# A change to a kernel

A Trainium2 kernel in Tile for eight cores. Each change is traced through the code before it is run; then its result is given, and at the end why.

## The inputs

From the reference program:

~~~python
D_MODEL = 1024
BATCH = 1
SEQ = 2048
DEPTH = 1
MIX_WIDTH = D_MODEL
ATT_WIDTH = MIX_WIDTH // 2
RWKV_WIDTH = MIX_WIDTH - ATT_WIDTH
HD_ATT = 64
H_ATT = ATT_WIDTH // HD_ATT
HD_RWKV = 64
H_RWKV = RWKV_WIDTH // HD_RWKV
Q_LORA = 256
KV_LATENT = 128
IDX_HEADS = 8
IDX_DIM = 64
TOPK_MAX = 256
Q_BLOCK = 128
NUM_BUCKETS = 32
MAX_DISTANCE = 128
DECAY_LORA = 64
AAA_LORA = 64
GATE_LORA = 160
GN_EPS = 64e-5
ATT_COLS = Q_LORA + KV_LATENT + IDX_DIM + IDX_HEADS
RWKV_COLS = 3 * RWKV_WIDTH + DECAY_LORA + AAA_LORA + GATE_LORA
IN_COLS = ATT_COLS + RWKV_COLS
D_FF = -(-8 * D_MODEL // 768) * 256
NORM_EPS = 1e-6
kernel_name = "hybrid_dsa_rwkv7_sandwich_adaln"
~~~

The reference program's inputs, by name, type and shape, before any split over the cores:

~~~text
x: bfloat16 [1, 2048, 1024]
c: bfloat16 [1, 1024]
rel_bias: bfloat16 [32, 8]
ada_w: bfloat16 [1, 1024, 6144]
ada_b: bfloat16 [1, 6144]
mix_pre_norm: bfloat16 [1, 1024]
mix_post_norm: bfloat16 [1, 1024]
ffn_pre_norm: bfloat16 [1, 1024]
ffn_post_norm: bfloat16 [1, 1024]
w_in: bfloat16 [1, 1024, 2280]
q_norm: bfloat16 [1, 256]
w_uq: bfloat16 [1, 256, 8, 64]
w_idx_q: bfloat16 [1, 256, 8, 64]
kv_norm: bfloat16 [1, 128]
idx_k_norm: bfloat16 [1, 64]
w_uk: bfloat16 [1, 8, 128, 64]
w_uv: bfloat16 [1, 8, 128, 64]
mu_shift: bfloat16 [1, 1824]
w0: bfloat16 [1, 512]
w_decay_up: bfloat16 [1, 64, 512]
a0: bfloat16 [1, 512]
w_aaa_up: bfloat16 [1, 64, 512]
w_gate_up: bfloat16 [1, 160, 512]
k_k: bfloat16 [1, 512]
k_a: bfloat16 [1, 512]
r_k: bfloat16 [1, 8, 64]
ln_x_gain: bfloat16 [1, 512]
ln_x_bias: bfloat16 [1, 512]
w_out: bfloat16 [1, 1024, 1024]
w_ffn_gate: bfloat16 [1, 1024, 2816]
w_ffn_up: bfloat16 [1, 1024, 2816]
w_ffn_down: bfloat16 [1, 2816, 1024]
~~~

## The kernel

This version passes the check below. Parts that the changes do not touch are left out, as marked.

~~~python
import contextlib
import ml_dtypes
import numpy as np
import concourse.bass as bass
import concourse.tile as tile
from concourse import mybir
from concourse.kernels.custom_comms.mesh import tile_mesh_allgather_device, tile_mesh_alltoall_device
F32 = mybir.dt.float32
BF = mybir.dt.bfloat16
FH = mybir.dt.float16
FR = mybir.dt.float32r
AF = mybir.ActivationFunctionType
OP = mybir.AluOpType
AX = mybir.AxisListType
GROUPS = [list(range(8))]
ALL8 = ("core_a", "core_b", "hbm")
NBIS = 13
DFF = 2816
NFT = DFF // 128
def input_shard_spec():
    return {"ada_w": (None, None, ALL8), "ada_b": (None, ALL8)}
def _t5_bucket(rel):
    nf = np.maximum(rel, 1).astype(np.float32)
    large = 16 + (np.log(nf / np.float32(16)) / np.float32(np.log(8.0)) * np.float32(16)).astype(np.int32)
    return np.where(rel < 16, rel, np.minimum(large, 31))
def _consts():
    p = np.arange(128)
# ... lines 28 to 37 left out
    D = np.zeros((128, 8, 128))
# ... lines 39 to 42 left out
    E = np.zeros((128, 16))
    E[p, p % 16] = 1
    cols["E"] = E
    F = np.zeros((128, 8))
# ... lines 47 to 54 left out
    cols["sel"] = sel.reshape(128, 128)
    cols["ones"] = np.ones((128, 128))
    off, n = {}, 0
    for k, v in cols.items():
        off[k] = (n, v.shape[1])
        n += v.shape[1]
    arr = np.concatenate(list(cols.values()), 1).astype(np.float32)
    return arr, off
class Arena:
    def __init__(self, pool, base, size):
        self.pool, self.cur, self.end, self.tags = pool, base, base + size, {}
    def __call__(self, shape, dt, name, tag=None, bufs=1, size=0):
        tag = tag or name
        if tag not in self.tags:
            n = mybir.dt.size(dt)
            for d in shape[1:]:
                n *= d
            n = max(size, (n + 31) // 32 * 32)
            self.tags[tag] = self.cur, bufs
            self.cur += n * bufs
            assert self.cur <= self.end, (name, self.cur, self.end)
        off, bufs = self.tags[tag]
        return self.pool.tile(shape, dt, name=name, tag=tag, bufs=bufs, offset=off)
def kernel(tc, ins, outs):
    with contextlib.ExitStack() as es:
        _kernel(tc, ins, outs, es)
def _kernel(tc, ins, outs, es):
    nc = tc.nc
    pid = nc.sync.partition_id()
    V, S, G, PE = nc.vector, nc.scalar, nc.gpsimd, nc.tensor
    dma = nc.sync.dma_start
    def mm(out, lhsT, rhs, start, stop):
        PE.matmul(out, lhsT, rhs, start=start, stop=stop, skip_group_check=True)
# ... lines 88 to 107 left out
    KB = 1024
    cp = Arena(big, 0 * KB, 44 * KB)
    attw = Arena(big, 44 * KB, 28 * KB)
    qsE = Arena(big, 72 * KB, 12 * KB)
    qs = Arena(big, 84 * KB, 56 * KB)
    qsB = Arena(big, 178 * KB, 28 * KB)
    rkA = Arena(big, 72 * KB, 8 * KB)
# ... lines 115 to 126 left out
    wk2 = Arena(big, 128 * KB, 12 * KB)
    fwA = Arena(big, 140 * KB, 25 * KB)
    fwX = Arena(big, 108 * KB, 16 * KB)
    fwW = Arena(big, 165 * KB, 40 * KB)
    fwD = Arena(big, 72 * KB, 55 * KB)
    fwO = Arena(big, 165 * KB, 32 * KB)
    PSB = {"ps": (0, 4), "wide": (0, 2), "acc": (8192, 1), "tp": (10240, 1), "r": (12288, 2), "acc2": (12288, 1), "tp2": (14336, 1)}
    def ps(tag="ps", dt=F32):
        off, bufs = PSB[tag]
        n = (512 if dt == F32 else 1024) * (2 if tag == "wide" else 1)
        return pp.tile([128, n], dt, name="ps_" + tag, tag=tag, bufs=bufs, offset=off)
    pos = {}
    def load_rows(part, dst, names, q):
        n = 0
        for name in names:
            src = ins[name]
            if len(src.shape) == 3:
                src = src.rearrange("o h d -> o (h d)")
            ln = src.shape[1]
            full, rem = ln // 128, ln % 128
            if full:
                q.dma_start(out=dst[n:n + full, :], in_=src[:, 0:full * 128].rearrange("o (a p) -> (o a) p", p=128))
            if rem:
                q.dma_start(out=dst[n + full:n + full + 1, 0:rem], in_=src[:, full * 128:ln])
            pos[name] = (part, n)
            n += full + (1 if rem else 0)
        return n
    crow = cp([14, 128], BF, "crow")
    load_rows(0, crow, ["c"], nc.sync)
    kb = cp([128, carr.shape[1]], BF, "kb")
    dma(out=kb[:, 0:256], in_=cdram[:, 0:256])
    nc.scalar.dma_start(out=crow[8:14, :], in_=ins["ada_b"].rearrange("o (a p) -> (o a) p", p=128))
    tabw = cp([1, 8], F32, "tabw")
    V.memset(tabw[:], 0.0)
    S.activation(tabw[:, 0:1], tabw[:, 1:2], AF.Exp)
    ada = qs([128, 8, 768], BF, "ada")
    adv = ins["ada_w"][0].rearrange("(k p) c -> p k c", p=128)
    for kt in range(0, 8, 2):
        dma(out=ada[:, kt:kt + 2, :], in_=adv[:, kt:kt + 2, :])
    vrow = [cp([128, 128], BF, f"vrow{i}") for i in range(2)]
    for i in range(2):
        G.memset(vrow[i][:], 0.0)
    load_rows(0, vrow[0], ["mix_pre_norm", "idx_k_norm", "kv_norm", "q_norm"], nc.sync)
    xc = qs([128, 2, 1024], BF, "xc")
    xi = cp([128, 2, 1024], BF, "xi")
    xcv = ins["x"].rearrange("o (r t p) d -> p (o r) t d", r=8, t=2)
    xiv = ins["x"].rearrange("o (t q r) d -> q t (o r) d", t=2, r=8)
    for t in range(2):
        dma(out=xc[:, t, :], in_=xcv[:, bass.ds(pid, 1), t, :].rearrange("q o d -> q (o d)"))
    watt = qs([128, 8, 456], BF, "watt")
    win = ins["w_in"][0].rearrange("(k p) c -> p k c", p=128)
    dma(out=watt[:, 0:4, 8:456], in_=win[:, 0:4, 0:448])
    kf = cp([128, c32.shape[1]], F32, "kf")
    rt = cp([128, 2], F32, "rt")
    xp = cp([8, 128], BF, "xp")
    wuq = qsE([128, 2, 512], BF, "wuq")
    wuk = qsE([128, 8, 64], BF, "wuk")
    rb = qsE([32, 8], BF, "rb")
    ohw = qsE([32, 376], BF, "ohw")
    rbw = qsE([32, 16 * 129], BF, "rbw")
    V.memset(rbw[:], 0.0)
    ones32 = cp([128, 128], F32, "ones32")
    V.memset(ones32[:], 1.0)
    wiq = qs([128, 2, 512], BF, "wiq")
    wrk = early([128, 8, 1824], BF, "wrk")
    wdu = early([128, 512], BF, "wdu")
    wgu = early([128, 2, 512], BF, "wgu")
    wuv = attw([128, 8, 64], BF, "wuv")
    def K(name):
        a, n = coff[name]
        return kb[:, a:a + n]
    identb = K("ident")
    id32 = cp([128, 128], F32, "id32")
    V.tensor_copy(id32[:], identb)
    ident32 = id32[:]
    ident16 = cp([128, 128], FH, "ident16")
    V.tensor_copy(ident16[:], identb)
    smask = cp([128, 1024], BF, "smask")
    G.memset(smask[:], 1.0)
    G.memset(smask[:].rearrange("p (c t) -> p c t", t=64)[:, :, 0], 0.0)
    nhalf = cp([128, 16], F32, "nhalf")
    G.memset(nhalf[:], -0.5)
    def rsqrt(out, in_):
        n = 1
        for d in in_.shape[1:]:
            n *= d
        G.tensor_tensor(out, in_, nhalf[:in_.shape[0], :n], op=OP.pow)
    def C(name, i=0, n=1):
        part, o = pos[name]
        return cv[:, 128 * part + o + i:128 * part + o + i + n]
    def row_stat(src, npart, ncol, inv_n, eps, out, tag):
        junk = cp([128, 1024], BF, "junk", bufs=1)
        S.activation(junk[:npart, :ncol], src, AF.Square, accum_out=out)
        V.tensor_scalar(out, out, inv_n, eps, op0=OP.mult, op1=OP.add)
        rsqrt(out, out)
    def rst(tag="rs", bufs=4):
        return cp([128, 1], F32, tag, bufs=bufs)
    def norm_x(xt, tag):
        rs = rst(tag, 1)
        row_stat(xt, 128, 1024, 1.0 / 1024, 1e-6, rs[:], tag)
        xn = qsB([128, 1024], F32, "xn" + tag)
        V.tensor_scalar(xn[:], xt, rs[:], None, op0=OP.mult)
        return xn
    pst = ps("ps", BF)
    PE.transpose(pst[:, :14], crow[:], identb[0:14, 0:14])
    ccol = cp([128, 14], F32, "ccol")
    V.tensor_copy(ccol[:], pst[:, :14])
# ... lines 234 to 242 left out
    for kt in range(8):
        for j in range(6):
            mm(psm[:, 2 * j:2 * j + 2], ada[:, kt, 128 * j:128 * j + 128], schl[:, kt, :], kt == 0 and j == 0, kt == 7)
    mod_my = cp([128, 6], F32, "mod_my")
    V.tensor_reduce(mod_my[:], psm[:, 0:12].rearrange("p (j t) -> p j t", t=2), axis=AX.X, op=OP.add)
# ... lines 248 to 251 left out
    tile_mesh_allgather_device(tc, mod[:], mod_my[:], "R p f -> S p R f", replica_groups=GROUPS)
    modv = mod[:].rearrange("p r j -> p (r j)")
    V.tensor_copy(xi[0:1, :, 0:4], mod[0:1, 0:2, 0:4])
    V.tensor_copy(xp[0:1, 0:4], mod[0:1, 0, 0:4])
# ... lines 256 to 265 left out
    V.tensor_copy(kb[0:1, 256:264], mod[0:1, :, 0])
    load_rows(1, vrow[1], ["w0", "a0", "k_k", "k_a", "r_k", "ln_x_gain", "ln_x_bias", "mu_shift", "ffn_pre_norm", "mix_post_norm", "ffn_post_norm"], nc.sync)
    dma(out=wiq[:], in_=ins["w_idx_q"][0].rearrange("(k p) h d -> p k (h d)", p=128))
    dma(out=kb[:, 256:], in_=cdram[:, 256:])
    dma(out=wuq[:], in_=ins["w_uq"][0].rearrange("(k p) h d -> p k (h d)", p=128))
    dma(out=wuk[:], in_=ins["w_uk"][0].rearrange("h c d -> c h d"))
    dma(out=rb[:], in_=ins["rel_bias"][:, :])
    dma(out=ohw[:], in_=ohdram[:, bass.ds(7 - pid, 376)])
    for kt in range(6):
        dma(out=wrk[:, kt, :], in_=win[:, kt, 456:2280])
    cv = cp([128, 256], F32, "cv")
    cvb = cp([128, 16], BF, "cvb")
    def load_cv(part):
        pst2 = ps("tp", BF)
        PE.transpose(pst2[:, :128], vrow[part][:], identb)
        V.tensor_copy(cv[:, 128 * part:128 * part + 128], pst2[:, :128])
        if part == 0:
            V.tensor_copy(cvb[:], pst2[:, :16])
    load_cv(0)
    xns = {}
    for t in range(2):
        xns["c", t] = norm_x(xc[:, t, :], "c" + str(t))
    s_m = cp([128, 8], F32, "s_m")
    V.scalar_tensor_tensor(s_m[:], modv[:, 8:16], 1.0, C("mix_pre_norm", 0, 8), op0=OP.add, op1=OP.mult)
    NH32 = 8
    hi_hi = qs([128, 8, 256], FH, "hi_hi")
    hi_lo = qsB([128, 8, 256], FH, "hi_lo")
    hc_hi = early([128, 8, 257], FH, "hc_hi")
    hc_lo = qsB([128, 8, 256], FH, "hc_lo")
    def norm_T(nm, hi, lo, coloff):
        for q in range(4):
            p = ps()
            for k in range(2):
                for t in range(2):
                    PE.transpose(p[:, 256 * k + 128 * t:256 * k + 128 * t + 128], xns[nm, t][:, 128 * (2 * q + k):128 * (2 * q + k) + 128], ident32)
            for k in range(2):
                kt = 2 * q + k
                h32 = qs([128, 256], F32, "h32", bufs=NH32)
                if kt % 4 != 3:
                    S.activation(h32[:], p[:, 256 * k:256 * k + 256], AF.Identity, bias=modv[:, kt:kt + 1], scale=s_m[:, kt:kt + 1])
                else:
                    V.tensor_scalar(h32[:], p[:, 256 * k:256 * k + 256], s_m[:, kt:kt + 1], modv[:, kt:kt + 1], op0=OP.mult, op1=OP.add)
                hs = hi[:, kt, coloff:coloff + 256]
                G.tensor_copy(hs, h32[:])
# ... lines 310 to 312 left out
    for _ in range(8):
        mm(warm[:], identb, xc[:, 1, 0:512], True, True)
    for t in range(2):
        xns["i", t] = norm_x(xi[:, t, :], "i" + str(t))
# ... lines 317 to 319 left out
    V.tensor_copy(ikn[:], pik[:, 0:1])
    kv_my = qs([128, 768], FH, "kv_my")
    pkv = [ps("r"), ps("r")]
    for kt in range(8):
        for t in range(2):
            for lo in (0, 1):
                l = hc_lo[:, kt, 128 * t:128 * t + 128] if lo else hc_hi[:, kt, 1 + 128 * t:129 + 128 * t]
                mm(pkv[t][:, 0:192], l, watt[:, kt, 264:456], lo == 0 and kt == 0, lo == 1 and kt == 7)
    kss = cp([128, 4], F32, "kss")
    for t in range(2):
# ... lines 330 to 334 left out
    for t in range(2):
        p = pkv[t]
        ri, rk = kss[:, 2 * t:2 * t + 1], kss[:, 2 * t + 1:2 * t + 2]
        ikd = qs([128, 2, 64], F32, "ikd", bufs=2)
        V.tensor_scalar(ikd[:], p[:, 128:192].unsqueeze(1).to_broadcast([128, 2, 64]), ri, None, op0=OP.mult)
        V.tensor_scalar(kv_my[:, 256 + 128 * t:384 + 128 * t], p[:, 0:128], rk, None, op0=OP.mult)
        p2 = ps("acc")
        PE.transpose(p2[:, 0:128], ikd[:].rearrange("p a b -> p (a b)"), ident32)
        ik32 = qs([128, 128], F32, "ik32", bufs=2)
        S.activation(ik32[:], p2[:, 0:128], AF.Copy, scale=ikn[:])
        sl = kv_my[:, 512 + 128 * t:640 + 128 * t]
# ... lines 346 to 363 left out
    pxp = ps("r", BF)
    PE.transpose(pxp[:, 0:8], xp[:], identb[0:8, 0:8])
    xpT = cp([128, 8], F32, "xpT")
    V.tensor_copy(xpT[:], pxp[:, 0:8])
    xsq = cp([128, 8], F32, "xsq")
    V.tensor_tensor(xsq[:], xpT[:], xpT[:], op=OP.mult)
    pxs = ps("r")
    mm(pxs[:, 0:8], ones32[:], xsq[:], True, True)
    V.tensor_reduce(xpr[:], pxs[:, 0:8], axis=AX.X, op=OP.add)
    V.tensor_scalar(xpr[:], xpr[:], 1.0 / 1024, 1e-6, op0=OP.mult, op1=OP.add)
# ... lines 374 to 376 left out
    V.tensor_tensor(hp[:], xpT[:], s_m[:], op=OP.mult)
    V.tensor_tensor(hp[:], hp[:], modv[:, 0:8], op=OP.add)
    V.tensor_scalar(hc_hi[:, :, 0], hp[:], rt[:, 1:2], None, op0=OP.mult)
    cq_hi = qsE([128, 2, 256], FH, "cq_hi")
    cq_lo = qs([128, 2, 256], FH, "cq_lo")
    iqT = attw([128, 2, 8, 128], FH, "iqT")
    iqlo = attw([64, 2, 8, 128], FH, "iqlo")
# ... lines 384 to 388 left out
    for t in range(2):
        p = ps()
        ps0.append(p)
        for kt in range(8):
            for lo in (0, 1):
                l = (hi_lo if lo else hi_hi)[:, kt, 128 * t:128 * t + 128]
                mm(p[:, 0:264], l, watt[:, kt, 0:264], lo == 0 and kt == 0, lo == 1 and kt == 7)
    rqs = cp([128, 2], F32, "rqs")
    for t in range(2):
# ... lines 398 to 401 left out
    for t in range(2):
        p = ps0[t]
        cqn = qs([128, 256], F32, "cqn", bufs=2)
        V.tensor_scalar(cqn[:], p[:, 8:264], rqs[:, t:t + 1], None, op0=OP.mult)
        cqns.append(cqn)
    for t in range(2):
# ... lines 408 to 410 left out
        for k in range(2):
            cqT = qs([128, 128], F32, "cqT", bufs=4)
            V.tensor_scalar(cqT[:], p5[:, 128 * k:128 * k + 128], C("q_norm", k), None, op0=OP.mult)
            S.activation(cq_hi[:, k, 128 * t:128 * t + 128], p5[:, 128 * k:128 * k + 128], AF.Copy, scale=C("q_norm", k))
# ... lines 415 to 421 left out
    for t in range(2):
        p6 = ps()
        for i, (a, k) in enumerate(((cq_hi, 0), (cq_hi, 1), (cq_lo, 0), (cq_lo, 1))):
            mm(p6[:], a[:, k, 128 * t:128 * t + 128], wiq[:, k, :], i == 0, i == 3)
        iq32 = qs([128, 8, 64], F32, "iq32", bufs=2)
        V.tensor_tensor(iq32[:], p6[:].rearrange("p (h d) -> p h d", h=8), aiw[:, t, :].unsqueeze(2).to_broadcast([128, 8, 64]), op=OP.mult)
        iqhl = qs([128, 8, 2, 64], FH, "iqhl", bufs=2)
        S.copy(iqhl[:], iq32[:].unsqueeze(2).to_broadcast([128, 8, 2, 64]))
        iql = qs([128, 8, 64], FH, "iql", bufs=2)
        V.tensor_tensor(iql[:], iq32[:], iqhl[:, :, 0, :], op=OP.subtract)
        iqhls.append(iqhl)
        iqls.append(iql)
    for t in range(2):
        p7 = ps("ps", FH)
        for h in range(8):
            PE.transpose(p7[:, 128 * h:128 * h + 128], iqhls[t][:, h].rearrange("p a b -> p (a b)"), ident16[:])
        S.copy(iqT[:, t].rearrange("p j (h i) -> p j h i", h=8), p7[:].rearrange("p (h j i) -> p j h i", h=8, j=8))
        p8 = ps("ps", FH)
        for h in range(8):
# ... lines 441 to 443 left out
    pw = ps("ps", BF)
    for a in range(4):
        PE.transpose(pw[:, 128 * a:128 * a + 128], wuk[:, 2 * a:2 * a + 2, :].rearrange("p h d -> p (h d)"), identb)
    S.copy(wukT[:].rearrange("p a c -> p (a c)"), pw[:, 0:512])
    for a in range(4):
        p = ps()
        for k in range(2):
            mm(p[:, 0:256], wuq[:, k, 128 * a:128 * a + 128], cq_hi[:, k, :], k == 0, k == 1)
        qT = qsE([128, 256], FH, "qT", bufs=2)
        S.copy(qT[:], p[:, 0:256])
        p2s = [ps(), ps()]
        for e in range(2):
            h = 2 * a + e
            mm(p2s[e][:, 0:256], wukT[64 * e:64 * e + 64, a, :], qT[64 * e:64 * e + 64, :], True, True)
            S.activation(qaT[:, :, :, 16 * h:16 * h + 16].rearrange("p t j i -> p (t j) i"), p2s[e][:, 0:256].rearrange("p (j i) -> p j i", i=16), AF.Copy, scale=kvg8[:])
    G.tensor_copy(rbw[:].rearrange("p (i x) -> p i x", x=129)[:, :, 0:128:16], rb[:].unsqueeze(1).to_broadcast([32, 16, 8]))
    pb = ps()
    for i in range(16):
        mm(pb[:, 0:256], rbw[:, 128 * i:128 * i + 128], ohw[:, 120 - 8 * i:376 - 8 * i], i == 0, i == 15)
    Bt = attw([128, 256], FH, "Bt")
    S.copy(Bt[:], pb[:, 0:256])
    def proj(i, m):
        p = ps("r")
        for kt in range(8):
            mm(p[:m, 0:257], wrk[:, kt, 128 * i:128 * i + m], hc_hi[:, kt, :], kt == 0, kt == 7)
        return p
    load_cv(1)
    omu = cp([128, 15], F32, "omu")
    V.tensor_scalar(omu[:], C("mu_shift", 0, 15), -1.0, 1.0, op0=OP.mult, op1=OP.add)
    def shifted(i, m, out):
        p = proj(i, m)
        s1 = ew([128, 257], F32, "s1", bufs=1)
        S.activation(s1[:m], p[:m, 0:257], AF.Copy, scale=C("mu_shift", i)[:m])
        V.scalar_tensor_tensor(out, p[:m, 1:257], omu[:m, i:i + 1], s1[:m, 0:256], op0=OP.mult, op1=OP.add)
    wa = early([128, 256], FH, "wa")
    shifted(12, 128, wa[:])
    S.activation(wa[0:64, :], wa[0:64, :], AF.Tanh)
    gd = early([128, 2, 256], FH, "gd")
    for i, m in ((0, 128), (1, 32)):
        shifted(13 + i, m, gd[:m, i, :])
        S.activation(gd[:m, i, :], gd[:m, i, :], AF.Tanh, scale=0.5)
        V.tensor_scalar(gd[:m, i, :], gd[:m, i, :], 0.5, 0.5, op0=OP.mult, op1=OP.add)
    A4 = [128, 4, 256]
    Rt = rkA(A4, BF, "Rt")
    Vt = ew(A4, BF, "Vt")
    gT = rkA(A4, BF, "gT")
    bv = rkA(A4, BF, "bv")
    tokV = rkA([128, 2, 4, 128], BF, "tokV")
    At, Kt, Btl, Kh, Bh = [ck(A4, BF, nm) for nm in ("At", "Kt", "Btl", "Kh", "Bh")]
    GC = cp([128, 4, 4], F32, "GC")
    hw0 = cp([128, 8], F32, "hw0")
# ... lines 495 to 499 left out
    CD = -0.5 * float(np.exp(-0.5))
# ... lines 501 to 505 left out
    L = rkB(A4, F32, "L")
# ... lines 507 to 537 left out
    V.tensor_scalar(f2(ld), f2(ld), CD, CD, op0=OP.mult, op1=OP.add)
    V.tensor_tensor_scan(f2(L), smask[:], f2(ld), 0.0, op0=OP.mult, op1=OP.add)
    S.activation(f2(Gf), f2(L), AF.Exp)
    S.activation(f2(Gi), f2(L), AF.Exp, scale=-1.0)
# ... lines 542 to 544 left out
    V.tensor_tensor(f2(k2), f2(k_), f2(t1), op=OP.mult)
# ... lines 546 to 558 left out
    V.tensor_tensor(f2(bb), f2(kk), f2(tha), op=OP.mult)
    V.tensor_tensor(f2(At), f2(kk), f2(Gp), op=OP.mult)
    V.tensor_tensor(f2(Btl), f2(bb), f2(Gi), op=OP.mult)
    V.tensor_tensor(f2(Kt), f2(k2), f2(Gi), op=OP.mult)
    V.tensor_tensor(f2(Rt), f2(r_), f2(Gf), op=OP.mult)
# ... lines 564 to 570 left out
    for a in range(4):
# ... lines 572 to 576 left out
        mm(pg[:, 0:256], wgu[0:32, 1, 128 * a:128 * a + 128], gd[0:32, 1, :], False, True)
        S.copy(gT[:, a, :], pg[:, 0:256])
    tok = {"V": tokV}
    for nm, src in (("A", At), ("V", Vt), ("B", Bh), ("K", Kh)):
        dst = tokV if nm == "V" else cr([128, 2, 4, 128], BF, "tok" + nm)
        p = ps("r", BF)
        for cpi in range(2):
            for a in range(4):
                o = 128 * (4 * cpi + a)
                PE.transpose(p[:, o:o + 128], src[:, a, 128 * cpi:128 * cpi + 128], identb)
        S.copy(dst[:].rearrange("p c a n -> p (c a n)"), p[:])
        tok[nm] = dst
    PQ = rkP([64, 4, 8, 128], BF, "PQ")
    DG = cr([128, 2, 8, 64], BF, "DG")
# ... lines 591 to 600 left out
    def v4(p):
        return p[:].rearrange("p (a n) -> p a n", a=4)
    P4 = [128, 4, 128]
    grp = {}
    def chunk_group(cpi, par):
        ptag = "ps" if cpi else "r"
        crx = cr1 if cpi else cr
        nb = 3 if cpi else 4
        sl = lambda T, a: T[64 * par:64 * par + 64, a, 128 * cpi:128 * cpi + 128]
        tk = lambda nm, a: tok[nm][:, cpi, a, 64 * par:64 * par + 64]
        def four(f):
            p = ps(ptag)
            for a in range(4):
                f(p[:, 128 * a:128 * a + 128], a)
            return p
        def masked(lh, rh, mask, dst):
            p = four(lambda o, a: mm(o, sl(lh, a), sl(rh, a), True, True))
            V.tensor_tensor(dst[:], v4(p), K(mask).unsqueeze(1).to_broadcast(P4), op=OP.mult)
            return dst
        gi = 2 * cpi + par
        NT = masked(Btl, At, "mup", cr(P4, BF, "NT0", bufs=2))
        N = cr(P4, BF, "N0", bufs=2)
        p = ps(ptag, BF)
        for a in range(4):
            PE.transpose(p[:, 128 * a:128 * a + 128], NT[:, a, :], identb)
        S.copy(N[:].rearrange("p a n -> p (a n)"), p[:, 0:512])
        AkT = masked(Kt, At, "mup", cr(P4, BF, "AkT", bufs=2))
        X = crx(P4, BF, f"X{cpi}", bufs=4)
        p = ps(ptag)
        for a in range(4):
            mm(p[:, 64 * a:64 * a + 64], AkT[:, a, :], tk("V", a), True, True)
        S.copy(X[:, :, 64:128], p[:, 0:256].rearrange("p (a n) -> p a n", a=4))
        G.tensor_copy(X[:, :, 0:64], tok["A"][:, cpi, :, 64 * par:64 * par + 64])
        yield
        for k in range(6):
            p = ps(ptag)
            mm(p[:], identb, X[:].rearrange("p a n -> p (a n)"), True, False)
            for a in range(4):
                mm(p[:, 128 * a:128 * a + 128], NT[:, a, :], X[:, a, :], False, True)
            Xn = rkC(P4, BF, f"XF{gi}", tag=f"XF{gi}") if k == 5 else crx(P4, BF, f"X{cpi}", bufs=4)
            (V.tensor_copy if k % 2 and cpi == 0 else S.copy)(Xn[:], v4(p))
            X = Xn
            if k < 5:
                pt = four(lambda o, a: mm(o, N[:, a, :], NT[:, a, :], True, True))
                NTn = crx(P4, BF, f"NTk{cpi}", bufs=nb)
                S.copy(NTn[:], v4(pt))
                if k < 4:
                    pn = four(lambda o, a: mm(o, NT[:, a, :], N[:, a, :], True, True))
                    Nn = crx(P4, BF, f"Nk{cpi}", bufs=nb)
                    S.copy(Nn[:], v4(pn))
                    N = Nn
                NT = NTn
# ... lines 653 to 669 left out
        FT = rkC([64, 4, 128], BF, f"FT{gi}")
# ... lines 671 to 676 left out
    def chunk_pair(cpi):
        gens = [chunk_group(cpi, par) for par in range(2)]
        while gens:
            for g in list(gens):
                if next(g, 1):
                    gens.remove(g)
# ... lines 683 to 702 left out
    def keyaps(base, k0, n):
        r = []
        k = k0
        while k < k0 + n:
            if k % 256 == 0 and k0 + n - k >= 256:
                m = (k0 + n - k) // 256
                r.append((k - k0, 256 * m, kvg[:, k // 256:k // 256 + m, base:base + 256]))
                k += 256 * m
            else:
                r.append((k - k0, 128, kvg[:, k // 256, base + k % 256:base + k % 256 + 128]))
                k += 128
        return r
    score = [scA([128, 1024 * (t + 1)], F32, f"score{t}") for t in range(2)]
    maskn = [attw([128, 1024 * (t + 1)], BF, f"maskn{t}") for t in range(2)]
    Bs = cp([128, 2], F32, "Bs")
    def idx_scores(t):
        bnd = cp([128, 4], F32, f"bnd{t}")
        nch = 2 * (t + 1)
        for c in range(nch):
            scps = ps("acc" if c % 2 == 0 else "tp")
            js = [j for j in range(7, -1, -1) if 128 * (8 * t + j + 1) > 512 * c]
            for j in js:
# ... lines 725 to 734 left out
            diag = c >= 2 * t
            pc = pen[:, 1 if diag else 0, 512 * (c % 2):512 * (c % 2) + 512]
            V.tensor_tensor(score[t][:, 512 * c:512 * c + 512], scps[:], pc, op=OP.add)
        B = Bs[:, t:t + 1]
# ... lines 739 to 743 left out
    def bisect(t):
        ZE, ZS = 1e-26, 2.0 ** -88
        nk = 1024 * (t + 1)
        na = 1024 * t
        nd = nk - na
        n1 = lambda nm: cp([128, 1], F32, f"{nm}{t}")
        tt_, cnt, sgn, u0, u1, z, sc, w, kth = [n1(nm) for nm in ("tt_", "cnt", "sgn", "u0", "u1", "z", "sc", "w", "kth")]
        B = Bs[:, t:t + 1]
        stp = cp([128, 32], F32, f"stp{t}")
        def junk():
            return scA([128, 2048], BF, "cjunk1", tag="cjunk") if t else bj0([128, 1024], BF, "cjunk0")
        def count():
            jk = junk()
            if t:
                jka = scA([128, 2048], BF, "cjunk2", tag="sc2")
                S.activation(jka[:, :na], score[t][:, nd:], AF.Sign, bias=tt_[:], scale=-1.0, accum_out=sgn[:])
            V.tensor_scalar(jk[:, :nd], score[t][:, :nd], tt_[:], 0.0, op0=OP.is_ge, op1=OP.add, accum_out=cnt[:])
            if t:
                V.scalar_tensor_tensor(cnt[:], cnt[:], 2.0, sgn[:], op0=OP.mult, op1=OP.subtract)
        lim = 512.0 - na if t else 256.0
        V.memset(tt_[:], ZE)
        count()
# ... lines 766 to 783 left out
        V.tensor_tensor(sc[:], sc[:], scl[:], op=OP.mult)
        a16 = scA([128, 2048], FH, "a16_1", tag="sc2") if t else bs0([128, 1024], FH, "a16_0", tag="sc2_0", size=4 * KB)
        lo6, hi6 = n1("lo6"), n1("hi6")
        V.tensor_scalar(lo6[:], inv[:], -60000.0, None, op0=OP.mult)
# ... lines 788 to 791 left out
        for it in range(2, NBIS):
            jk = scA([128, 2048], FH, "cjunk1h", tag="cjunk") if t else bj0([128, 1024], FH, "cjunk0h", tag="cjunk0")
            V.tensor_scalar(jk[:, :nk], a16[:, :nk], tt_[:], 0.0, op0=OP.is_ge, op1=OP.add, accum_out=cnt[:])
            V.tensor_scalar(cnt[:], cnt[:], 256.0, -0.5, op0=OP.is_ge, op1=OP.add)
# ... lines 796 to 802 left out
        V.tensor_scalar(jk[:, :nk], score[t][:], tt_[:], 0.0, op0=OP.is_ge, op1=OP.add, accum_out=cnt[:])
        sc2 = scA([128, 2048], F32, "sc2_1", tag="sc2") if t else bs0([128, 1024], F32, "sc2_0", tag="sc2_0")
        V.scalar_tensor_tensor(sc2[:, :nk], jk[:, :nk], -1e32, score[t][:], op0=OP.mult, op1=OP.add)
        v8 = cp([128, 8], F32, f"v8_{t}")
# ... lines 807 to 819 left out
    XB = cs([64, 8, 128], BF, "XB", bufs=2)
    G.memset(XB[:, :, 64:128], 0.0)
    G.tensor_copy(XB[:, :, 0:64], ident32[0:64, 0:64].unsqueeze(1).to_broadcast([64, 8, 64]))
    for c in range(4):
        XBn = cs([64, 8, 128], BF, "XB", bufs=2)
        for hf in range(2):
            p = ps("r")
            pv = p[0:64].rearrange("p (a n) -> p a n", a=4)
            mm(pv[:, :, 64:128], identb[0:64, 0:64], PQ[:, c, 4 * hf:4 * hf + 4, 64:128], True, False)
            for h in range(4 * hf, 4 * hf + 4):
                mm(p[0:64, 128 * (h - 4 * hf):128 * (h - 4 * hf) + 128], PQ[:, c, h, 0:64], XB[:, h, :], False, True)
            (V.tensor_copy if hf else S.copy)(XBn[:, 4 * hf:4 * hf + 4, :], pv)
        XB = XBn
    st_my = cs([64, 2, 8, 64], BF, "st_my")
    p = ps("r", BF)
    for h in range(8):
        PE.transpose(p[0:64, 64 * h:64 * h + 64], XB[:, h, 0:64], identb[0:64, 0:64])
    S.copy(st_my[:, 0].rearrange("p h n -> p (h n)"), p[0:64, 0:512])
    G.tensor_copy(st_my[:, 1], XB[:, :, 64:128])
    stg = cs([64, 8, 1024], BF, "stg")
# ... lines 840 to 843 left out
    for R in range(1, 7):
        p = ps("r")
        mm(p[0:64, :], identb[0:64, 0:64], stg[:, R, 512:1024], True, False)
        for h in range(8):
            mm(p[0:64, 64 * h:64 * h + 64], stg[:, R, 64 * h:64 * h + 64], Sall[:, R, 64 * h:64 * h + 64], False, True)
        S.copy(Sall[:, R + 1, :], p[0:64, :])
    Sc = rkB([64, 4, 512], BF, "Sc", tag="lp")
    V.tensor_copy(Sc[:, 0, :], Sall[:, bass.ds(V.partition_id(), 1), :].rearrange("p o n -> p (o n)"))
    for c in range(3):
        p = ps("r")
        mm(p[0:64, :], identb[0:64, 0:64], PQ[:, c, :, 64:128], True, False)
        for h in range(8):
            mm(p[0:64, 64 * h:64 * h + 64], PQ[:, c, h, 0:64], Sc[:, c, 64 * h:64 * h + 64], False, True)
        S.copy(Sc[:, c + 1, :], p[0:64, :])
    yr_my = cp([128, 8, 4, 32], BF, "yr_my")
    for cpi in range(2):
# ... lines 860 to 884 left out
        y = cs([128, 4, 128], FH, "y", tag="st_my")
        for a in range(4):
            S.activation(y[:, a, :], pt[:, 128 * a:128 * a + 128], AF.Identity, bias=C("ln_x_bias", a), scale=C("ln_x_gain", a))
        V.tensor_tensor(y[:], y[:], bv[:, :, 128 * cpi:128 * cpi + 128], op=OP.add)
        V.tensor_tensor(yr_my[:, :, :, 16 * cpi:16 * cpi + 16].rearrange("p s a m -> p a m s"), y[:].rearrange("p a (m s) -> p a m s", s=8), gT[:, :, 128 * cpi:128 * cpi + 128].rearrange("p a (m s) -> p a m s", s=8), op=OP.mult)
    yrT = cp([128, 8, 4, 32], BF, "yrT")
    tile_mesh_alltoall_device(tc, yrT[:].rearrange("p s a m -> p s (a m)"), yr_my[:].rearrange("p s a m -> p s (a m)"), replica_groups=GROUPS)
    yrc = attw([128, 4, 256], BF, "yrc")
    G.tensor_copy(yrc[:].rearrange("p a (s m) -> p a s m", s=8), yrT[:].rearrange("p s a m -> p a s m"))
    oT = attw([128, 8, 256], FH, "oT")
    yT = attw([128, 4, 256], BF, "yT")
    osbs = []
    def attention(t, j):
        nb = 8 * t + j + 1
        n = 128 * nb
        nu = t + 1
        nms = cp([128, 2], F32, "nms", bufs=3)
        sms = cp([128, 2], F32, "sms", bufs=3)
        sfx = "2" if t == 1 and j % 2 else ""
        ops = ps("acc" + sfx)
        for un in range(nu):
            k0 = 1024 * un
            nk = min(1024, n - k0)
            p = ps("wide")
            for c0 in range(0, nk, 512):
                w = min(512, nk - c0)
                for o, ww, ap in keyaps(0, k0 + c0, w):
                    mm(p[:, c0 + o:c0 + o + ww], qaT[:, t, j, :], ap, o == 0, False)
                b0 = max(n - 256, k0 + c0, 0)
                b1 = k0 + c0 + w
                if b1 > b0:
                    mm(p[:, b0 - k0:b1 - k0], ident16[:], Bt[:, b0 - (n - 256):b1 - (n - 256)], False, False)
                mm(p[:, c0:c0 + w], K("R")[:, 128 * j:128 * j + 128], maskn[t][:, k0 + c0:k0 + c0 + w], False, True)
            V.tensor_reduce(nms[:, un:un + 1], p[:, 0:nk], axis=AX.X, op=OP.max, negate=True)
            pr = wk2([128, 1024], FH, "pr", bufs=3)
            S.activation(pr[:, 0:nk], p[:, 0:nk], AF.Exp, bias=nms[:, un:un + 1], accum_out=sms[:, un:un + 1])
            pt = ps("tp" + sfx, FH)
            for b in range(nk // 128):
                PE.transpose(pt[:, 128 * b:128 * b + 128], pr[:, 128 * b:128 * b + 128], ident16[:])
            pT = wk2([128, 1024], FH, "pT", bufs=3)
            if (2 * j + un) % 3:
                V.tensor_copy(pT[:, 0:nk], pt[:, 0:nk])
            else:
                S.copy(pT[:, 0:nk], pt[:, 0:nk])
            for b in range(nk // 128):
                kb_ = k0 // 128 + b
                mm(ops[:, 128 * un:128 * un + 128], pT[:, 128 * b:128 * b + 128], kvg[:, kb_ // 2, 256 + 128 * (kb_ % 2):384 + 128 * (kb_ % 2)], un == 0 and b == 0, b == nk // 128 - 1)
        osb = cp([128, 128], FH, "osb", bufs=6)
        osbs.append(osb)
        wn = cp([128, 2], F32, "wn", bufs=3)
        if nu == 1:
            V.reciprocal(wn[:, 0:1], sms[:, 0:1])
            V.tensor_scalar(osb[:], ops[:, 0:128], wn[:, 0:1], None, op0=OP.mult)
        else:
            nm = cp([128, 1], F32, "nm", bufs=3)
            V.tensor_reduce(nm[:], nms[:], axis=AX.X, op=OP.min)
            S.activation(wn[:], nms[:], AF.Exp, bias=nm[:], scale=-1.0)
            V.tensor_tensor(sms[:], sms[:], wn[:], op=OP.mult)
            V.tensor_reduce(nm[:], sms[:], axis=AX.X, op=OP.add)
            V.reciprocal(nm[:], nm[:])
            V.tensor_scalar(wn[:], wn[:], nm[:], None, op0=OP.mult)
            o0 = cp([128, 128], F32, "o0", bufs=2)
            S.activation(o0[:], ops[:, 0:128], AF.Copy, scale=wn[:, 0:1])
            V.scalar_tensor_tensor(osb[:], ops[:, 128:256], wn[:, 1:2], o0[:], op0=OP.mult, op1=OP.add)
        if j % 4 == 3:
            pt = ps("tp" + sfx, FH)
            for q in range(4):
                PE.transpose(pt[:, 128 * q:128 * q + 128], osbs[q][:], ident16[:])
            S.activation(oT[:, :, 128 * t + 16 * j - 48:128 * t + 16 * j + 16].rearrange("p h (q i) -> p h q i", q=4), pt[:, 0:512].rearrange("p (q h i) -> p h q i", q=4, h=8), AF.Copy, scale=C("kv_norm"))
            del osbs[:]
    def out_heads(t):
        for a in range(4):
            p = ps()
            for e in range(2):
                mm(p[64 * e:64 * e + 64, 0:128], wuv[:, 2 * a + e, :], oT[:, 2 * a + e, 128 * t:128 * t + 128], True, True)
            S.copy(yT[:, a, 128 * t:128 * t + 128], p[:, 0:128])
    for j in range(8):
        attention(0, j)
    out_heads(0)
    s_f = cp([128, 8], F32, "s_f")
    V.scalar_tensor_tensor(s_f[:], modv[:, 32:40], 1.0, C("ffn_pre_norm", 0, 8), op0=OP.add, op1=OP.mult)
    g_m = cp([128, 8], F32, "g_m")
    V.tensor_tensor(g_m[:], modv[:, 16:24], C("mix_post_norm", 0, 8), op=OP.mult)
    g_f = cp([128, 8], F32, "g_f")
    V.tensor_tensor(g_f[:], modv[:, 40:48], C("ffn_post_norm", 0, 8), op=OP.mult)
    def bcast_rows(col, nm):
        o = fwA([128, 1024], BF, nm)
        for q in range(2):
            p = ps("r")
            for k in range(4):
                dg = cp([128, 128], FH, "dg", bufs=2)
                V.tensor_scalar(dg[:], identb, col[:, 4 * q + k:4 * q + k + 1], None, op0=OP.mult)
                mm(p[:, 128 * k:128 * k + 128], K("ones"), dg[:], True, True)
            S.copy(o[:, 512 * q:512 * q + 512], p[:])
        return o
    gmv = bcast_rows(g_m, "gmv")
    gfv = bcast_rows(g_f, "gfv")
    x1 = fwA([128, 2, 1024], F32, "x1")
    hfT = fwA([128, 8, 256], FH, "hfT")
    wo = ins["w_out"][0].rearrange("(k p) c -> p k c", p=128)
    wots = []
    for k in range(0, 8, 2):
        wot = fwX([128, 2, 1024], BF, "wot", bufs=4)
        dma(out=wot[:], in_=wo[:, k:k + 2, :])
        wots.append(wot)
    def post(pq, resid, gv, out):
        ss = cp([128, 2], F32, "ss2", bufs=2)
        junk = cp([128, 1024], BF, "junk", bufs=1)
        for q in range(2):
            S.activation(junk[:, 0:512], pq[q][:], AF.Square, accum_out=ss[:, q:q + 1])
        V.tensor_tensor(ss[:, 0:1], ss[:, 0:1], ss[:, 1:2], op=OP.add)
        V.tensor_scalar(ss[:, 0:1], ss[:, 0:1], 1.0 / 1024, 1e-6, op0=OP.mult, op1=OP.add)
        r = rst("rsp", 2)
        rsqrt(r[:], ss[:, 0:1])
        for q in range(2):
            tmp = fwA([128, 512], F32, "tmp", bufs=2)
            V.scalar_tensor_tensor(tmp[:], pq[q][:], r[:], gv[:, 512 * q:512 * q + 512], op0=OP.mult, op1=OP.mult)
            V.tensor_tensor(out[:, 512 * q:512 * q + 512], tmp[:], resid[:, 512 * q:512 * q + 512], op=OP.add)
    def mix_out(t):
        pmx = [ps("ps"), ps("ps")]
        for k in range(8):
            l = yT[:, k, 128 * t:128 * t + 128] if k < 4 else yrc[:, k - 4, 128 * t:128 * t + 128]
            for q in range(2):
                mm(pmx[q][:], l, wots[k // 2][:, k % 2, 512 * q:512 * q + 512], k == 0, k == 7)
        post(pmx, xi[:, t, :], gmv, x1[:, t, :])
        rs = rst("rsx", 2)
        row_stat(x1[:, t, :], 128, 1024, 1.0 / 1024, 1e-6, rs[:], "rsx")
        xn = fwA([128, 1024], FH, "x1n")
        V.tensor_scalar(xn[:], x1[:, t, :], rs[:], None, op0=OP.mult)
        p = ps("r", FH)
        for k in range(8):
            PE.transpose(p[:, 128 * k:128 * k + 128], xn[:, 128 * k:128 * k + 128], ident16[:])
        for k in range(8):
            if k % 2:
                V.tensor_scalar(hfT[:, k, 128 * t:128 * t + 128], p[:, 128 * k:128 * k + 128], s_f[:, k:k + 1], modv[:, 24 + k:25 + k], op0=OP.mult, op1=OP.add)
            else:
                S.activation(hfT[:, k, 128 * t:128 * t + 128], p[:, 128 * k:128 * k + 128], AF.Identity, scale=s_f[:, k:k + 1], bias=modv[:, 24 + k:25 + k])
    attention(1, 0)
    attention(1, 1)
    attention(1, 2)
    attention(1, 3)
    attention(1, 4)
    mix_out(0)
    wgv = ins["w_ffn_gate"][0].rearrange("(k p) c -> p k c", p=128)
    wuv_ = ins["w_ffn_up"][0].rearrange("(k p) c -> p k c", p=128)
    wdv = ins["w_ffn_down"][0].rearrange("(k p) c -> p k c", p=128)
    actT = fwD([128, NFT, 256], FH, "actT")
    wts = []
    def after_yr(T):
        G.tensor_copy(T, yrT[0:1, 7, 0, 0:8])
    for f in range(0, NFT, 2):
        wg2 = fwW([128, 8, 256], BF, "wg2", tag="ws", bufs=10)
        if f < 10:
            after_yr(wg2[0:1, 0, 0:8])
        dma(out=wg2[:], in_=wgv[:, :, 128 * f:128 * f + 256])
        wu2 = fwW([128, 8, 256], BF, "wu2", tag="ws", bufs=10)
        if f < 10:
            after_yr(wu2[0:1, 0, 0:8])
        dma(out=wu2[:], in_=wuv_[:, :, 128 * f:128 * f + 256])
        wd2 = fwD([128, 2, 1024], BF, "wd2", tag="wd2", bufs=11)
        after_yr(wd2[0:1, 0, 0:8])
        G.dma_start(out=wd2[:], in_=wdv[:, f:f + 2, :])
        wts.append((wg2, wu2, wd2))
    def gate_up(f, c0, nc_):
        wg2, wu2, wd2 = wts[f // 2]
        e = f % 2
        p = ps()
        for kt in range(8):
            mm(p[:, 0:nc_], wg2[:, kt, 128 * e:128 * e + 128], hfT[:, kt, c0:c0 + nc_], kt == 0, kt == 7)
        for kt in range(8):
            mm(p[:, 256:256 + nc_], wu2[:, kt, 128 * e:128 * e + 128], hfT[:, kt, c0:c0 + nc_], False, kt == 7)
        sl_ = fwA([128, 256], F32, "sl_", bufs=3)
        S.activation(sl_[:, :nc_], p[:, 0:nc_], AF.Tanh, scale=0.5)
        V.scalar_tensor_tensor(sl_[:, :nc_], sl_[:, :nc_], 1.0, p[:, 0:nc_], op0=OP.add, op1=OP.mult)
        V.scalar_tensor_tensor(actT[:, f, c0:c0 + nc_], sl_[:, :nc_], 0.5, p[:, 256:256 + nc_], op0=OP.mult, op1=OP.mult)
    def down(f, t, pf):
        for q in range(2):
            mm(pf[q][:], actT[:, f, 128 * t:128 * t + 128], wts[f // 2][2][:, f % 2, 512 * q:512 * q + 512], f == 0, f == NFT - 1)
    attention(1, 5)
    attention(1, 6)
    attention(1, 7)
    out_heads(1)
    NF0 = 8
    for f in range(NF0):
        gate_up(f, 0, 128)
    mix_out(1)
    pf0 = [ps("acc"), ps("tp")]
    for f in range(NF0):
        gate_up(f, 128, 128)
        down(f, 0, pf0)
    for f in range(NF0, NFT):
        gate_up(f, 0, 256)
        down(f, 0, pf0)
    pf1 = [ps("r"), ps("r")]
    for f in range(NFT):
        down(f, 1, pf1)
    ov = outs[0].rearrange("o (t q r) d -> q t (o r) d", t=2, r=8)
    for t, pf in ((0, pf0), (1, pf1)):
        ob = fwA([128, 1024], BF, f"ob{t}", tag="x1n")
        og = [fwO([128, 8, 512], BF, f"og{t}{q}") for q in range(2)]
        post(pf, x1[:, t, :], gfv, ob[:])
        with tc.collective(replica_groups=GROUPS, shared_outs=[og[0][:], og[1][:]], sems=2) as cc:
            for q in range(2):
# ... lines 1088 to 1093 left out
~~~

## The check

Each version is built for the chip and then run in the instruction-level simulator with its race detector on. The run must end, and the outputs must be finite and agree with the reference within bounds. A version can fail by a data race, a semaphore race, a deadlock, NaN or inf, wrong values, a read of memory that it has not written, or a refusal by the build. The simulator fills memory that was never written with NaN and refuses most reads of bytes that still belong to an earlier tile. Tile gives a tile its slot at its first write; tiles of one tag take their slots in the order in which the code first writes them, while other ready work may be reordered; a deadlock over slots is found when the kernel is built.

## Change 1, to the kernel above

~~~diff
--- before.py
+++ after.py
@@ -151,7 +151,7 @@
             pos[name] = (part, n)
             n += full + (1 if rem else 0)
         return n
-    crow = cp([14, 128], BF, "crow")
+    crow = qs([14, 128], BF, "crow")
     load_rows(0, crow, ["c"], nc.sync)
     kb = cp([128, carr.shape[1]], BF, "kb")
     dma(out=kb[:, 0:256], in_=cdram[:, 0:256])
@@ -185,7 +185,7 @@
     ohw = qsE([32, 376], BF, "ohw")
     rbw = qsE([32, 16 * 129], BF, "rbw")
     V.memset(rbw[:], 0.0)
-    ones32 = cp([128, 128], F32, "ones32")
+    ones32 = qs([128, 128], F32, "ones32")
     V.memset(ones32[:], 1.0)
     wiq = qs([128, 2, 512], BF, "wiq")
     wrk = early([128, 8, 1824], BF, "wrk")
@@ -287,7 +287,7 @@
         xns["c", t] = norm_x(xc[:, t, :], "c" + str(t))
     s_m = cp([128, 8], F32, "s_m")
     V.scalar_tensor_tensor(s_m[:], modv[:, 8:16], 1.0, C("mix_pre_norm", 0, 8), op0=OP.add, op1=OP.mult)
-    NH32 = 8
+    NH32 = 7
     hi_hi = qs([128, 8, 256], FH, "hi_hi")
     hi_lo = qsB([128, 8, 256], FH, "hi_lo")
     hc_hi = early([128, 8, 257], FH, "hc_hi")
@@ -462,6 +462,24 @@
         mm(pb[:, 0:256], rbw[:, 128 * i:128 * i + 128], ohw[:, 120 - 8 * i:376 - 8 * i], i == 0, i == 15)
     Bt = attw([128, 256], FH, "Bt")
     S.copy(Bt[:], pb[:, 0:256])
+    s_f = cp([128, 8], F32, "s_f")
+    V.scalar_tensor_tensor(s_f[:], modv[:, 32:40], 1.0, C("ffn_pre_norm", 0, 8), op0=OP.add, op1=OP.mult)
+    g_m = cp([128, 8], F32, "g_m")
+    V.tensor_tensor(g_m[:], modv[:, 16:24], C("mix_post_norm", 0, 8), op=OP.mult)
+    g_f = cp([128, 8], F32, "g_f")
+    V.tensor_tensor(g_f[:], modv[:, 40:48], C("ffn_post_norm", 0, 8), op=OP.mult)
+    def bcast_rows(col, nm):
+        o = cp([128, 1024], BF, nm)
+        for q in range(2):
+            p = ps()
+            for k in range(4):
+                dg = cp([128, 128], FH, "dg", bufs=2)
+                V.tensor_scalar(dg[:], identb, col[:, 4 * q + k:4 * q + k + 1], None, op0=OP.mult)
+                mm(p[:, 128 * k:128 * k + 128], K("ones"), dg[:], True, True)
+            S.copy(o[:, 512 * q:512 * q + 512], p[:])
+        return o
+    gmv = bcast_rows(g_m, "gmv")
+    gfv = bcast_rows(g_f, "gfv")
     def proj(i, m):
         p = ps("r")
         for kt in range(8):
@@ -900,7 +918,7 @@
         nu = t + 1
         nms = cp([128, 2], F32, "nms", bufs=3)
         sms = cp([128, 2], F32, "sms", bufs=3)
-        sfx = "2" if t == 1 and j % 2 else ""
+        sfx = ""
         ops = ps("acc" + sfx)
         for un in range(nu):
             k0 = 1024 * un
@@ -961,24 +979,6 @@
     for j in range(8):
         attention(0, j)
     out_heads(0)
-    s_f = cp([128, 8], F32, "s_f")
-    V.scalar_tensor_tensor(s_f[:], modv[:, 32:40], 1.0, C("ffn_pre_norm", 0, 8), op0=OP.add, op1=OP.mult)
-    g_m = cp([128, 8], F32, "g_m")
-    V.tensor_tensor(g_m[:], modv[:, 16:24], C("mix_post_norm", 0, 8), op=OP.mult)
-    g_f = cp([128, 8], F32, "g_f")
-    V.tensor_tensor(g_f[:], modv[:, 40:48], C("ffn_post_norm", 0, 8), op=OP.mult)
-    def bcast_rows(col, nm):
-        o = fwA([128, 1024], BF, nm)
-        for q in range(2):
-            p = ps("r")
-            for k in range(4):
-                dg = cp([128, 128], FH, "dg", bufs=2)
-                V.tensor_scalar(dg[:], identb, col[:, 4 * q + k:4 * q + k + 1], None, op0=OP.mult)
-                mm(p[:, 128 * k:128 * k + 128], K("ones"), dg[:], True, True)
-            S.copy(o[:, 512 * q:512 * q + 512], p[:])
-        return o
-    gmv = bcast_rows(g_m, "gmv")
-    gfv = bcast_rows(g_f, "gfv")
     x1 = fwA([128, 2, 1024], F32, "x1")
     hfT = fwA([128, 8, 256], FH, "hfT")
     wo = ins["w_out"][0].rearrange("(k p) c -> p k c", p=128)
@@ -1001,7 +1001,8 @@
             V.scalar_tensor_tensor(tmp[:], pq[q][:], r[:], gv[:, 512 * q:512 * q + 512], op0=OP.mult, op1=OP.mult)
             V.tensor_tensor(out[:, 512 * q:512 * q + 512], tmp[:], resid[:, 512 * q:512 * q + 512], op=OP.add)
     def mix_out(t):
-        pmx = [ps("ps"), ps("ps")]
+        ptag = "ps" if t else "r"
+        pmx = [ps(ptag), ps(ptag)]
         for k in range(8):
             l = yT[:, k, 128 * t:128 * t + 128] if k < 4 else yrc[:, k - 4, 128 * t:128 * t + 128]
             for q in range(2):
@@ -1011,7 +1012,7 @@
         row_stat(x1[:, t, :], 128, 1024, 1.0 / 1024, 1e-6, rs[:], "rsx")
         xn = fwA([128, 1024], FH, "x1n")
         V.tensor_scalar(xn[:], x1[:, t, :], rs[:], None, op0=OP.mult)
-        p = ps("r", FH)
+        p = ps(ptag, FH)
         for k in range(8):
             PE.transpose(p[:, 128 * k:128 * k + 128], xn[:, 128 * k:128 * k + 128], ident16[:])
         for k in range(8):
@@ -1019,11 +1020,6 @@
                 V.tensor_scalar(hfT[:, k, 128 * t:128 * t + 128], p[:, 128 * k:128 * k + 128], s_f[:, k:k + 1], modv[:, 24 + k:25 + k], op0=OP.mult, op1=OP.add)
             else:
                 S.activation(hfT[:, k, 128 * t:128 * t + 128], p[:, 128 * k:128 * k + 128], AF.Identity, scale=s_f[:, k:k + 1], bias=modv[:, 24 + k:25 + k])
-    attention(1, 0)
-    attention(1, 1)
-    attention(1, 2)
-    attention(1, 3)
-    attention(1, 4)
     mix_out(0)
     wgv = ins["w_ffn_gate"][0].rearrange("(k p) c -> p k c", p=128)
     wuv_ = ins["w_ffn_up"][0].rearrange("(k p) c -> p k c", p=128)
@@ -1045,10 +1041,10 @@
         after_yr(wd2[0:1, 0, 0:8])
         G.dma_start(out=wd2[:], in_=wdv[:, f:f + 2, :])
         wts.append((wg2, wu2, wd2))
-    def gate_up(f, c0, nc_):
+    def gate_up(f, c0, nc_, ptag="ps"):
         wg2, wu2, wd2 = wts[f // 2]
         e = f % 2
-        p = ps()
+        p = ps(ptag)
         for kt in range(8):
             mm(p[:, 0:nc_], wg2[:, kt, 128 * e:128 * e + 128], hfT[:, kt, c0:c0 + nc_], kt == 0, kt == 7)
         for kt in range(8):
@@ -1060,13 +1056,18 @@
     def down(f, t, pf):
         for q in range(2):
             mm(pf[q][:], actT[:, f, 128 * t:128 * t + 128], wts[f // 2][2][:, f % 2, 512 * q:512 * q + 512], f == 0, f == NFT - 1)
+    attention(1, 0)
+    attention(1, 1)
+    attention(1, 2)
+    attention(1, 3)
+    attention(1, 4)
     attention(1, 5)
     attention(1, 6)
     attention(1, 7)
-    out_heads(1)
     NF0 = 8
     for f in range(NF0):
-        gate_up(f, 0, 128)
+        gate_up(f, 0, 128, "r")
+    out_heads(1)
     mix_out(1)
     pf0 = [ps("acc"), ps("tp")]
     for f in range(NF0):
~~~

### Trace

1. Hunks in order.
 - `crow` moves from arena `cp` to `qs` (256 B per partition).
 - `ones32` moves from `cp` to `qs` (512 B).
 - `NH32` goes from 8 to 7, for tag `h32` in `qs`.
 - After `Bt` and before `def proj`, new early code: `s_f`, `g_m`, `g_f`, `bcast_rows`, `gmv`, `gfv`. The rows now sit in `cp` instead of `fwA`, and PSUM tag `ps` replaces `r`.
 - `sfx` becomes `""`, so tags `acc2` and `tp2` are no longer used.
 - The old block of the same names is removed after `out_heads(0)`.
 - `mix_out` takes tag `r` for t=0 and `ps` for t=1, its transpose included.
 - `attention(1, 0)` to `attention(1, 4)` move behind `mix_out(0)` and the weight prefetch.
 - `gate_up` gets a `ptag`; the first eight calls use `r`, and `out_heads(1)` comes after them.

2. `crow` in `qs`. `load_rows(0, crow, ["c"], nc.sync)` writes rows 0 to 7 and the scalar queue's DMA writes `crow[8:14, :]`. The transpose reads `crow[:]` with `identb[0:14, 0:14]`. All 14 rows are written under the same name before that read, and the tile is the first of its arena. Operand kinds are unchanged.

3. Space in `qs`. Added: 256 + 512 = 768 B. Removed: one `h32` slot, 256 × 4 = 1024 B. The net is 256 B less, so the 56 KB assertion cannot trip because of this hunk. Offsets stay multiples of 32, since 256 and 512 both are.

4. Are seven `h32` slots enough? One `norm_T` call makes eight tiles, two per q. For q=0 slots 0 and 1 are used, for q=2 slots 4 and 5. For q=3 the seventh tile takes slot 6 and the eighth waits for slot 0. The printed reader is `G.tensor_copy(hs, h32[:])`; the `lo` subtraction is in left-out lines 310 to 312. No printed line holds a tile of q=0 until q=3, so slot 0 can come free. No fault is shown.

5. `ones32` in `qs`. The writer is `V.memset(ones32[:], 1.0)`, and the printed reader is `mm(pxs[:, 0:8], ones32[:], xsq[:], True, True)`. Other readers could stand in left-out lines; nothing is assumed about them.

6. The early block: every operand needs its writer.
 - `s_f` reads `modv[:, 32:40]`. `modv` is a view of `mod`, filled by the allgather well before, so that operand is written.
 - It also reads `C("ffn_pre_norm", 0, 8)`. By `part, o = pos[name]` and `return cv[:, 128 * part + o + i:...]`, the column depends on the part.

7. Which part is `ffn_pre_norm`? The call is `load_rows(1, vrow[1], ["w0", "a0", "k_k", "k_a", "r_k", "ln_x_gain", "ln_x_bias", "mu_shift", "ffn_pre_norm", "mix_post_norm", "ffn_post_norm"], nc.sync)`. `pos` therefore holds part 1. Row offsets by length: w0, a0, k_k, k_a, r_k, ln_x_gain and ln_x_bias have 512 elements, 4 rows each, giving 28. `mu_shift` takes 15 rows (the kernel reads `C("mu_shift", 0, 15)`), giving 43. So `ffn_pre_norm` is at 43, `mix_post_norm` at 51 and `ffn_post_norm` at 59. The read of `s_f` is `cv[:, 171:179]`, that of `g_m` is `cv[:, 179:187]`, that of `g_f` is `cv[:, 187:195]`. Since `pos` is already filled, Python raises no KeyError.

8. Who writes `cv[:, 128:256]`? Only `V.tensor_copy(cv[:, 128 * part:128 * part + 128], pst2[:, :128])` with part = 1. The printed calls are `load_cv(0)`, directly after the definition, and `load_cv(1)`. Is `load_cv(1)` in front of the new block? The inserted block ends at `gfv = bcast_rows(g_f, "gfv")` and is followed by `def proj(i, m):`. After `proj` comes `load_cv(1)`. So the three reads are traced before the write. In the old place, after `out_heads(0)`, they came long after it.

9. Could the scheduler move the write ahead? The read of `cv[:, 171:179]` comes first in program order, so the later write of the same bytes is a write-after-read, and Tile must keep it behind the read. No schedule can fill these columns first.

10. Could the bytes hold something valid? `cv = cp([128, 256], F32, "cv")` has its own tag in `cp`, whose range 0 to 44 KB is given only to distinct tags, so no earlier tile of that arena left data there. The tile owns its slot since `load_cv(0)`, which wrote columns 0 to 127 only. Columns 171 to 194 were never written and hold the NaN fill. A second `load_cv(1)` in left-out lines is nowhere indicated, and the printed one would then be superfluous.

11. What follows from it? `s_f`, `g_m` and `g_f` become NaN in `V.scalar_tensor_tensor` and `V.tensor_tensor`. `dg` is `identb` times a NaN column, so `gmv` and `gfv` are NaN, and then `x1`, `hfT` and the outputs. The cause is the read of unwritten columns, and it is met at `s_f`.

12. Space in `cp`. `gmv` and `gfv` add 2 × 2048 = 4096 B; `crow` and `ones32` free 768 B. The net is +3328 B. `kb` depends on `_consts`, partly left out, and `kf` on `c32`, made in left-out lines, so the total cannot be formed. A refusal by the assertion stays possible but is not shown.

13. PSUM of the new block. `ps()` gives one bank of four. Each of the four matmuls writes 128 disjoint columns with `start=True`; per the Trainium skill's page on PSUM, `first_mm` clears bits over the bank and not data, and none of these four accumulates. The copy out then reads intact values. This closes.

14. `mix_out(0)` on tag `r`, two slots at 12288 and 14336. `pmx` takes both; the transpose tile is the third and waits for one slot. `post` reads both `pq[q]` before `xn` is made, so a slot comes free before `PE.transpose` is due. There is no cycle. With `sfx = ""` the aliases `acc2` and `tp2` on these banks are gone.

15. `attention(1, j)` after the prefetch. Late `wd2` slots lie in 83 to 127 KB and overlap `wot` in 108 to 124 KB, held until `mix_out(1)`. Attention needs neither GpSimd nor `wd2`, and `mix_out(1)` stood behind the prefetch before as well. `gate_up(f, 0, 128, "r")` reads `hfT[:, kt, 0:128]`, written by `mix_out(0)`. `oT` for t=1 is complete after j=7, and `out_heads(1)` comes later. Nothing fails here by the printed lines.

16. Weighing. The read of `cv[:, 171:195]` before `load_cv(1)` is certain on every schedule and is met early. The `cp` total is only an open possibility. NaN in the outputs would be its consequence. The forecast is a failure through a read of memory never written, first at `s_f`.

Verdict before the run: it reads memory that it has not written, or goes out of bounds (chance of passing: 3 in 100).

### Result

The version read memory that it had not written, or went out of bounds.

~~~text
concourse.bass_interp.WorkerFailure: Worker process crashed during simulation: 2 (exit code 1), 3 (exit code 1), 5 (exit code 1), 6 (exit code 1), 7 (exit code 1), 8 (exit code 1)
Worker 2 raised RuntimeError: Attempt to read data for sbuf tensor cv_265 (id: 39) accessed memory that's uninitialized
(The other workers' errors are in this exception's `raised`, and on stderr.)
~~~

## Trying a fix

Steps 7 to 10 found it: worker 2's `cv_265` is tile `cv`, whose columns 171 to 194 the early block reads before `load_cv(1)`. The repair must write part 1 first; moving that call above `s_f` keeps the early rows.

~~~diff
--- before.py
+++ after.py
@@ -463,4 +463,5 @@
     Bt = attw([128, 256], FH, "Bt")
     S.copy(Bt[:], pb[:, 0:256])
+    load_cv(1)
     s_f = cp([128, 8], F32, "s_f")
     V.scalar_tensor_tensor(s_f[:], modv[:, 32:40], 1.0, C("ffn_pre_norm", 0, 8), op0=OP.add, op1=OP.mult)
@@ -486,5 +487,4 @@
             mm(p[:m, 0:257], wrk[:, kt, 128 * i:128 * i + m], hc_hi[:, kt, :], kt == 0, kt == 7)
         return p
-    load_cv(1)
     omu = cp([128, 15], F32, "omu")
     V.tensor_scalar(omu[:], C("mu_shift", 0, 15), -1.0, 1.0, op0=OP.mult, op1=OP.add)
~~~

The copy into `cv[:, 128:256]` now precedes all three reads, and `vrow[1]` is loaded long before. No `tp` tile is passed over, so the slot order stays, and no space is added. The failing version reached the simulator, so the `cp` total fitted and no slot deadlock was found. What remains is a fault that the early crash hid, in the moved attention calls or the new PSUM tags; that seems unlikely. Chance of passing: 90 in 100.

The patched version passed the check.

The pass confirms that filling part 1 before the three reads is enough; the patched version was not run on a chip. It cures the fault, for the columns hold the real gains when the early block reads them. The early rows and every other hunk stay; the only change of order is that the part 1 transpose and copy now precede the row block. Tracing the row block after `load_cv(1)` instead would put the write before the three reads as well; that was not run. No hunk was tested alone.

## Why change 1 failed

The deciding rule is how Tile tracks dependencies: it keeps a write behind an earlier-traced read of the same bytes, so a write traced later cannot feed that read. Before the change, the lines stood after `out_heads(0)`, far behind `load_cv(1)`. On a chip (not run) the reads would take whatever bytes SBUF held, and `gmv` and `gfv` scale every output row.

The trace in hindsight. The forecast of the failure was right. Step 8 decided it by placing `load_cv(1)` after `def proj`, and step 9 excluded a rescue by reordering. The recounts hold: offsets 43, 51 and 59; 256 B less in `qs`; 3328 B more in `cp`; `wd2` from 83 to 127 KB. Step 4 left the readers in lines 310 to 312 open, step 5 other readers of `ones32`, and step 12 the total of `cp`. The patched version carries the same seven `h32` slots, the same moved tiles and the same `cp` growth, so those doubts are settled for the check. That `s_f` is the first refused read, as step 16 has it, stays likely: the message names the tensor and not the instruction. The NaN spread in step 11 was not seen, since the run stopped at the read.

To carry over. When a block that reads through a name table such as `C(...)` is moved earlier, look for the call that fills those columns (`load_cv(1)`), not just for the call that registers the name in `pos`.
